# Modulated transformer block with Fourier mixing, local attention and expert routing

A Trainium2 kernel in raw Bass, and a series of changes to it. Each change is traced through the code, then its result is given.

Weights stream in on the sync queue into a four-slot `raw` ring; the scalar engine makes a high part, the vector engine subtracts it for a low part, and the tensor engine multiplies with both, two 128-row tiles per unit. The phases follow one another: modulation and input projection, Fourier mixing, attention over eight heads with cached context, a gated merge, the output projection, then routing and rounds of experts. The pool queue loads constants and biases and stages each head into `st` and `cst`, two heads deep. All engines run their own streams inside one block, and counting semaphores order them: `lo_ready` and `unit_used` for weight units, and one per handed-over buffer, such as `pv_done`, `merged_ready` or `x1_ready`. Several counters start at `ONE`, so that the first use of a bank or buffer passes without a predecessor.

## The inputs

The reference program's inputs, by name, type and shape:

~~~text
x_prompt: float32 [1, 128, 2048]
x_sample: float32 [1, 128, 2048]
cache_k_ctx: float32 [1, 1, 128, 8, 128]
cache_v_ctx: float32 [1, 1, 128, 8, 128]
c: float32 [1, 2048]
c_ctx: float32 [2048]
norm1_g: float32 [1, 2048]
norm2_g: float32 [1, 2048]
w_ada: float32 [1, 2048, 12288]
b_ada: float32 [1, 12288]
w_in: float32 [1, 2048, 8192]
b_in: float32 [1, 8192]
w_fourier: float32 [1, 1024, 2048]
w_na_o: float32 [1, 1024, 2048]
rpb: float32 [1, 8, 15, 31]
w_out: float32 [1, 2048, 2048]
w_router_group: float32 [1, 2048, 4]
b_router_group: float32 [1, 4]
w_router_expert: float32 [1, 2048, 16]
b_router_expert: float32 [1, 16]
w_exp_gate: float32 [1, 16, 2048, 512]
w_exp_up: float32 [1, 16, 2048, 512]
w_exp_down: float32 [1, 16, 512, 2048]
final_norm_g: float32 [2048]
~~~

## The kernel

This version passes the check below. Parts that the changes do not touch are left out, as marked.

~~~python
from contextlib import ExitStack
import numpy as np
import concourse.bass as bass
from concourse import mybir
ALU = mybir.AluOpType
ACT = mybir.ActivationFunctionType
F32 = mybir.dt.float32
F32R = mybir.dt.float32r
X = mybir.AxisListType.X
P = 128
TOK = 128
NS = 2
D = 2048
KD = D // P
COL = 512
HEADS, HD = 8, 128
NA = HEADS * HD
FW, FG, FGD = 1024, 4, 256
KF = FW // P
GRID_W, ROWS, WIN = 64, 2, 16
NG, EPG, NE, EH = 4, 4, 16, 512
KE = EH // P
SCALE = float(HD) ** -0.5
EPS = 1e-6
LOAD_K, UNIT_K = 4, 2
RAW, AHEAD = 4, 4
CHUNK_UNITS = KD // UNIT_K
ONE = 1
C_ID = 0
C_DFTN = C_ID + P
C_DFTC = C_DFTN + 2 * TOK
C_MASK = C_DFTC + 2 * 2 * FGD
C_SEL = C_MASK + TOK
C_SELB = C_SEL + NS
C_FIRST = C_SELB + NS * P
C_ALL = C_FIRST + EPG
R_BEFORE = 0
R_ONES = R_BEFORE + TOK
R_SLOT = R_ONES + TOK
R_SUM = R_SLOT + 2 * 64
R_ALL = R_SUM + 64
CAP, PAIR = 64, 2
PAIRS = NE // PAIR
def shape_constants():
# ... lines 45 to 57 left out
    c[:, C_MASK:C_SEL] = np.where(np.tile(ok, (ROWS, ROWS)), 0.0, -1e30)
# ... lines 59 to 67 left out
def routing_constants():
    c = np.ones((P, R_ALL), np.float32)
    c[:, R_BEFORE:R_ONES] = np.triu(np.ones((TOK, TOK)), 1)
    c[:, R_SLOT:R_SUM] = np.tile(np.arange(CAP), 2)
    c[:, R_SUM:] = np.tile(np.eye(CAP), (2, 1))
    return c
class Tally:
    def __init__(self, engine, sem):
        self.engine, self.sem, self.base, self.n = engine, sem, 0, 0
    def mark(self, instruction):
        instruction.then_inc(self.sem, 1)
        self.n += 1
    def settle(self):
        self.engine.wait_ge(self.sem, self.base + self.n)
    def enter(self, i, per, first=0):
        self.start, self.per = self.base + self.n, per
        self.base, self.n = i * per + (self.start - first * per), 0
    def leave(self, count):
        assert self.n == self.per, (self.n, self.per)
        self.base, self.n = self.start + count * self.per, 0
def backbone_step(nc, x_prompt, x_sample, cache_k, cache_v, c, c_ctx, norm1_g, norm2_g, w_ada, b_ada,
# ... lines 89 to 104 left out
    NR = HEADS * 3
    skew = nc.dram_tensor("bias_rows", [GRID_W, NR, P], F32, kind="Internal")
    with ExitStack() as ctx:
        at = [16512]
        def region(size):
            at[0] += size
            return at[0] - size
        def place(name, shape, offset, dt=F32):
            return nc.alloc_sbuf_tensor_at(name, shape, dt, offset=offset).ap()
        def own(name, shape, dt=F32):
            size = 4 * int(np.prod(shape[1:]))
            return place(name, shape, region((size + 31) // 32 * 32), dt)
        def sem(name):
            return ctx.enter_context(nc.semaphore(name))
        KB = 1024
        h_hi = own("h_hi", [P, KD, NS, TOK], F32R)
        h_lo = own("h_lo", [P, KD, NS, TOK], F32R)
        H = 16512
# ... lines 123 to 125 left out
        A, F, B = region(32 * KB), region(32 * KB), region(16 * KB)
# ... lines 127 to 166 left out
        C = region((4 * C_ALL + 31) // 32 * 32)
# ... lines 168 to 194 left out
        bank = [ctx.enter_context(nc.psum_tensor(f"bank{i}", [P, COL], F32)) for i in range(8)]
# ... lines 196 to 232 left out
            sem("gather_done"), sem("xg_ready"), sem("gu_ready"), sem("guT_done"))
        key_moved, rounds_done, tail_step = sem("key_moved"), sem("rounds_done"), sem("tail_step")
        x2_ready, chunk_squares = sem("x2_ready"), sem("chunk_squares")
        pickd_ready, hid_split, hidT_ready = sem("pickd_ready"), sem("hid_split"), sem("hidT_ready")
        d_ready, scatter_done = sem("d_ready"), sem("scatter_done")
        y_added = sem("y_added")
        route_arg, route_exp = sem("route_arg"), sem("route_exp")
        gfin_in, ga2_done, y_ready, out_sent, kv_sent = (
            sem("gfin_in"), sem("ga2_done"), sem("y_ready"), sem("out_sent"), sem("kv_sent"))
        dve_step, act_step = sem("dve_step"), sem("act_step")
        U_ADA1 = 0
        U_PROJ = U_ADA1 + 8 * CHUNK_UNITS
        U_ATT = U_PROJ + 16 * CHUNK_UNITS
        U_MERGE = U_ATT + 8 * CHUNK_UNITS
        U_OUT = U_MERGE + 4 * 24
        U_MOE = U_OUT + 4 * CHUNK_UNITS
        U_ROUND = NE * 3 * CHUNK_UNITS
        FILLS = 4 + 8 * PAIRS
        DOWN = [(0, 0), (0, 1), (1, 0), (1, 1), (0, 2), (0, 3), (1, 2), (1, 3)]
# ... lines 252 to 260 left out
        def steps(engine, r, run):
            first = r * U_ROUND + U_MOE
            run("first", 0, r * PAIRS, first)
            with engine.Fori(1, PAIRS) as p:
                run("both", p, r * PAIRS + p, p * 48 + first - 16)
            run("last", PAIRS, r * PAIRS + PAIRS, first + U_ROUND - 16)
        SCATTER = {"first": {}, "both": {("gu", 0, 13): 0, ("gu", 1, 1): 1, ("gu", 1, 13): 2},
                   "last": {("dn", 3, 0): 0, ("dn", 4, 0): 1, ("dn", 7, 0): 2}}
        ADD = {"first": {}, "both": {("gu", 0, 14): 0, ("gu", 1, 2): 1, ("gu", 1, 14): 2},
               "last": {("dn", 3, 1): 0, ("dn", 4, 1): 1, ("dn", 7, 1): 2}}
        def round_count(engine):
            engine.wait_ge(rounds_ready, 1)
            return engine.value_load(rounds[0:1, 0:1], min_val=1, max_val=NS * TOK // CAP)
        block = ctx.enter_context(nc.Block())
        @block.sync
        def _(sp):
            def load(view, k0, col, first_load, j, wait=True):
                if wait:
                    sp.wait_ge(lo_ready, 2 * (first_load + j - RAW + 1))
                    sp.sem_inc(slots_freed, 1)
                sp.dma_start(raw[:, j % RAW], view[:, bass.ds(k0, LOAD_K), bass.ds(col, COL)]
                             ).then_inc(raw_landed[j % RAW], 16)
            def chunk(view, tiles, col, first_load, j, k0=0, wait=True):
                for n in range(tiles // LOAD_K):
                    load(view, k0 + LOAD_K * n, col, first_load, j + n, wait)
            chunk(ada_v, KD, 0, 0, 0, wait=False)
            with sp.Fori(1, 8) as i:
                chunk(ada_v, KD, i * COL, i * 4, 0)
            with sp.Fori(0, 4) as i:
                base = i * 16 + U_PROJ // 2
                chunk(ada_v, KD, i * COL + 2 * D, base, 0)
                chunk(in_v, KD, i * (2 * COL), base, 4)
                chunk(ada_v, KD, i * COL + 3 * D, base, 8)
                chunk(in_v, KD, i * (2 * COL) + COL, base, 12)
            with sp.Fori(0, 4) as i:
                base = i * 8 + U_ATT // 2
                chunk(ada_v, KD, i * COL + 4 * D, base, 0)
                chunk(ada_v, KD, i * COL + 5 * D, base, 4)
            with sp.Fori(0, 4) as i:
                base = i * 12 + U_MERGE // 2
                chunk(in_v, KD, i * COL + FW + 3 * NA, base, 0)
                chunk(in_v, KD, i * COL + FW + 3 * NA + D, base, 4)
                chunk(fo_v, KF, i * COL, base, 8)
                chunk(na_v, KF, i * COL, base, 10)
            with sp.Fori(0, 4) as i:
                chunk(out_v, KD, i * COL, i * 4 + U_OUT // 2, 0)
            def step_loads(mode, p, first_load, numbers):
                for n in numbers:
                    kind, a, b = sequence(mode)[2 * n]
                    if kind == "gu":
                        load((gate_v, up_v)[b // 8], (p * PAIR + a) * KD + b % 8 // 2 * LOAD_K, 0, first_load, n)
                    else:
                        x, col = DOWN[a]
                        load(down_v, (p * PAIR + x - PAIR) * KE, col * COL, first_load, n)
            step_loads("first", 0, U_MOE // 2, range(2))
            with sp.Fori(0, round_count(sp)) as r:
                base = r * (U_ROUND // 2) + U_MOE // 2
                step_loads("first", 0, base, range(2, 16))
                with sp.Fori(1, PAIRS) as p:
                    step_loads("both", p, p * 24 + base - 8, range(24))
                step_loads("last", PAIRS, base + U_ROUND // 2 - 8, range(8))
                step_loads("first", 0, base + U_ROUND // 2, range(2))
            for n in range(D // COL):
                for s in range(NS):
                    sp.wait_ge(y_ready, n * NS + s + 1)
                    sp.dma_start(y_v[s][:, n * COL:(n + 1) * COL],
                                 x1[:, s, n * COL:(n + 1) * COL]).then_inc(out_sent, 16)
            sp.wait_ge(out_sent, 16 * NS * (D // COL))
            sp.wait_ge(kv_sent, 32)
        @block.gpsimd
        def _(pool):
            nc.gpsimd.memset(rpbpad[:], 0.0).then_inc(pad_zero, 1)
            pool.dma_start(cst_all[:], constants).then_inc(consts_in, 16)
            pool.wait_ge(h_ready, 1)
            pool.wait_ge(pad_zero, 1)
            for h in range(HEADS):
                pool.dma_start(rpbpad[3 * h:3 * h + 3, 48:48 + 2 * WIN - 1], rpb[0, h, 6:9, :]).then_inc(rpb_in, 16)
            pool.dma_start(wr[:, :, 0:NG], rg_v).then_inc(router_in, 16)
            pool.dma_start(wr[:, :, NG:], re_v).then_inc(router_in, 16)
            pool.dma_start(br[:, 0:NG], b_rg[0].partition_broadcast(P)).then_inc(router_in, 16)
            pool.dma_start(br[:, NG:], b_re[0].partition_broadcast(P)).then_inc(router_in, 16)
            pool.wait_ge(rpb_in, 16 * HEADS)
            sk = skew.ap()
            pool.dma_start(sk.rearrange("c r j -> r c j"),
# ... lines 345 to 347 left out
            for r in range(ROWS):
                for kr in range(ROWS):
                    pool.dma_start(bias[r * GRID_W:(r + 1) * GRID_W, :, kr],
                                   bass.AP(sk.tensor, (1 - r + kr) * P + GRID_W - 1,
                                           [[NR * P - 1, GRID_W], [3 * P, HEADS], [1, GRID_W]])
                                   ).then_inc(bias_in, 16)
            def load_bin(col, j):
                pool.dma_start(bin_[:, j], b_in[0, bass.ds(col, COL)].partition_broadcast(P)
                               ).then_inc(bin_landed[j], 16)
            for j in range(2):
                load_bin(j * COL, j)
            with pool.Fori(0, 3) as i:
                for j in range(2):
                    pool.wait_ge(proj_evac, i * 2 + j + 1 + ONE)
                    load_bin(i * (2 * COL) + (2 + j) * COL, j)
            pool.wait_ge(proj_evac, 8 + ONE)
            for n, dst in enumerate((new_k, new_v)):
                pool.dma_start(dst.rearrange("a l t h d -> (a l t) (h d)"),
                               uqkv[:, 0, FW + (1 + n) * NA:FW + (2 + n) * NA]).then_inc(kv_sent, 16)
            heads = uqkv[:].rearrange("p s (c h d) -> p s c h d", c=4, h=HEADS)
            def stage(h, j):
                pool.dma_start(cst[:, j, 0:1], kc_v[:, bass.ds(h, 1), :]).then_inc(ctx_landed[j], 16)
                pool.dma_start(cst[:, j, 1:2], vc_v[:, bass.ds(h, 1), :]).then_inc(ctx_landed[j], 16)
                for s in range(NS):
                    copy = nc.gpsimd.tensor_copy(st[:, j, s].rearrange("p c (a d) -> p c a d", a=1), heads[:, s, 1:4, bass.ds(h, 1), :])
                copy.then_inc(head_staged, 1)
            pool.wait_ge(dft2_done, 4)
            for j in range(2):
                stage(j, j)
            pool.dma_start(cst_route[:], routing).then_inc(routing_in, 16)
            with pool.Fori(0, 3) as i:
                for j in range(2):
                    pool.wait_ge(pv_done, i * 2 + j + 1)
                    stage(i * 2 + 2 + j, j)
            load_col = FW + 3 * NA
            for j in range(2):
                load_bin(load_col + j * D, j)
            with pool.Fori(0, 3) as i:
                for j in range(2):
# ... lines 387 to 393 left out
            pool.dma_start(gfin[:], final_g.partition_broadcast(P)).then_inc(gfin_in, 16)
            pool.wait_ge(routing_in, 16)
            pool.wait_ge(skew_out, 16)
        @block.tensor
        def _(pe):
            def unit(n0, u, products):
                pe.wait_ge(lo_ready, n0 + u + 1)
                for t in range(UNIT_K):
                    last = products(t, w_hi[:, u % AHEAD, t], w_lo[:, u % AHEAD, t])
                last.then_inc(unit_used, 1)
                return last
            def ada_chunk(n0, u0, chunk):
                pe.wait_ge(ada_evac, chunk + ONE)
                for u in range(CHUNK_UNITS):
                    def products(t, wh, wl):
                        k = UNIT_K * u + t
                        lhs = cvec[:, 4 * k:4 * k + P]
                        nc.tensor.matmul(adaP[:], lhs, wh, start=k == 0, stop=False)
                        return nc.tensor.matmul(adaP[:], lhs, wl, start=False, stop=k == KD - 1)
                    unit(n0, u0 + u, products)
            def split_units(n0, u0, units, hi, lo, banks, k_all, between=None):
                for u in range(units):
                    if u == 2 and between:
                        between()
                    def products(t, wh, wl):
                        k = UNIT_K * u + t
                        for s in range(NS):
                            o = bank[banks[s]][:]
                            nc.tensor.matmul(o, hi[:, k, s], wh, start=k == 0, stop=False)
                            nc.tensor.matmul(o, hi[:, k, s], wl, start=False, stop=False)
                            last = nc.tensor.matmul(o, lo[:, k, s], wh, start=False, stop=k == k_all - 1)
                        return last
                    unit(n0, u0 + u, products)
            for starts_at_one in (modT_done, mT_done, scatter_done, pickT_done):
                pe.sem_inc(starts_at_one, ONE)
            pe.wait_ge(consts_in, 16)
            pe.wait_ge(rows_in, 16 * 4)
            nc.tensor.transpose(bank[0][:, 0:6 * KD], vecrows[:], ident[0:6 * KD, 0:6 * KD]).then_inc(vecT_done, 1)
            pe.wait_ge(cvec_ready, 1)
            def modT(n):
                pe.wait_ge(modrow_ready, n + 1)
                pe.wait_ge(modT_evac, n + ONE)
                for b in range(COL // P):
                    last = nc.tensor.matmul(modP[:, b * NS:(b + 1) * NS], modrow[0:4, b * P:(b + 1) * P],
                                            cst_all[0:4, C_SEL:C_SEL + NS], start=True, stop=True)
                last.then_inc(modT_done, 1)
# ... lines 440 to 442 left out
            def norm_transposes(x, n):
                pe.wait_ge(diag_ready, n)
                for b in range(8):
                    s, g = b % NS, b // NS
                    for j in range(4):
                        k = 4 * g + j
                        last = nc.tensor.matmul(bank[b][:, j * P:(j + 1) * P], x[:, s, k * P:(k + 1) * P],
                                                diag[:, s], start=True, stop=True)
                    last.then_inc(norm_done, 1)
            pe.wait_ge(ada_evac, 8 + ONE)
            pe.wait_ge(modT_evac, 8 + ONE)
            pe.wait_ge(vecT_ready, 1)
            norm_transposes(x0, 1)
            pe.wait_ge(h_ready, 8)
            with pe.Fori(0, 4) as i:
                n0 = i * (4 * CHUNK_UNITS) + U_PROJ
                for j in range(2):
                    ada_chunk(n0, 2 * j * CHUNK_UNITS, i * 2 + 8 + j)
                    pe.wait_ge(proj_evac, i * 2 + ONE)
                    split_units(n0, (2 * j + 1) * CHUNK_UNITS, CHUNK_UNITS, h_hi, h_lo, (2 * j, 2 * j + 1), KD)
                modT(i + 8)
            pe.wait_ge(proj_evac, 8 + ONE)
            pe.wait_ge(ada_evac, 16 + ONE)
            pe.wait_ge(modT_evac, 12 + ONE)
            pe.wait_ge(skew_out, 16)
            pe.wait_ge(wrs_ready, 1)
            for b in range(8):
                for s in range(NS):
                    last = nc.tensor.matmul(bank[b][:, s * 256:(s + 1) * 256], uqkv[:, s, b * P:(b + 1) * P],
                                            dftn, start=True, stop=True)
                last.then_inc(dft1_done, 1)
            pe.wait_ge(dft1_act, 4)
            pe.wait_ge(dft1_dve, 4)
            for o in range(4):
                hh, gp = o % 2, o // 2
                for n in range(4):
                    half, cs = n // 2, n % 2
                    last = nc.tensor.matmul(bank[o][:], dftc[:, half, cs, hh * P:(hh + 1) * P],
                                            fa[:, half, cs, 2 * gp:2 * gp + 2], start=n == 0, stop=n == 3)
                last.then_inc(dft2_done, 1)
            pe.wait_ge(dft2_lo, 4)
            def transpose_probs(h):
                pe.wait_ge(probs_ready, h + 1)
                for n in range(3):
                    last = nc.tensor.transpose(bank[3][:, n * P:(n + 1) * P], prb[:, n], ident)
                last.then_inc(prT_done, 1)
            def probs_values(h, j):
                pe.wait_ge(prT_ready, h + 1)
                pe.wait_ge(o_ready, h + ONE)
                nc.tensor.matmul(bank[4][:, 0:P], st[:, j, 0, 2], prT[:, 0], start=True, stop=True)
                nc.tensor.matmul(bank[4][:, P:2 * P], cst[:, j, 1], prT[:, 1], start=True, stop=False)
                nc.tensor.matmul(bank[4][:, P:2 * P], st[:, j, 1, 2], prT[:, 2],
                                 start=False, stop=True).then_inc(pv_done, 1)
            def head_pair(i, first):
                n0 = i * (2 * CHUNK_UNITS) + U_ATT
                for j in range(2):
                    h = i * 2 + j
                    pe.wait_ge(ada_evac, i * 2 + 16 + j + ONE)
                    for u in range(CHUNK_UNITS):
                        if u == 1:
                            pe.wait_ge(head_staged, h + 1)
                            pe.wait_ge(ctx_landed[j], (i + 1) * 32)
                            for n in range(4):
                                nc.tensor.transpose(bank[0][:, n * P:(n + 1) * P], st[:, j, n // 2, n % 2], ident)
                            nc.tensor.transpose(bank[1][:, 0:P], cst[:, j, 0], ident).then_inc(qk_done, 1)
                            if j or not first:
                                transpose_probs(h - 1)
                        if u == 3 and (j or not first):
                            probs_values(h - 1, 1 - j)
                        if u == 4:
                            pe.wait_ge(qkT_ready, h + 1)
                            pe.wait_ge(kcT_ready, h + 1)
                            nc.tensor.matmul(bank[2][:, 0:P], qkT[:, 0], qkT[:, 1], start=True, stop=True)
                            nc.tensor.matmul(bank[2][:, P:2 * P], qkT[:, 2], kcT[:], start=True, stop=True)
                            nc.tensor.matmul(bank[2][:, 2 * P:3 * P], qkT[:, 2], qkT[:, 3],
                                             start=True, stop=True).then_inc(scores_done, 1)
                        def products(t, wh, wl):
                            k = UNIT_K * u + t
                            lhs = cvec[:, 4 * k:4 * k + P]
                            nc.tensor.matmul(adaP[:], lhs, wh, start=k == 0, stop=False)
                            return nc.tensor.matmul(adaP[:], lhs, wl, start=False, stop=k == KD - 1)
                        unit(n0, j * CHUNK_UNITS + u, products)
                    if j == 0:
                        modT(i + 12)
            head_pair(0, True)
            with pe.Fori(1, HEADS // 2) as i:
                head_pair(i, False)
            transpose_probs(HEADS - 1)
            probs_values(HEADS - 1, 1)
            pe.wait_ge(ada_evac, 24 + ONE)
            pe.wait_ge(modT_evac, 16 + ONE)
            def merged_transposes(i):
                pe.wait_ge(merged_ready, i + 1)
                for s in range(NS):
                    for b in range(4):
                        last = nc.tensor.transpose(bank[4 + s][:, b * P:(b + 1) * P],
                                                   ma[:, s, b * P:(b + 1) * P], ident)
                    last.then_inc(mT_done, 1)
            def merge_chunk(i, first):
                n0 = i * 24 + U_MERGE
                split_units(n0, 0, 8, h_hi, h_lo, (0, 1), KD, None if first else lambda: merged_transposes(i - 1))
                split_units(n0, 8, 8, h_hi, h_lo, (2, 3), KD)
                pe.wait_ge(m_ready, i * 2 + ONE)
                pe.wait_ge(o_ready, HEADS + ONE)
                split_units(n0, 16, 4, f_hi, f_lo, (4, 5), KF)
                split_units(n0, 20, 4, o_hi, o_lo, (6, 7), KF)
            merge_chunk(0, True)
            with pe.Fori(1, D // COL) as i:
                merge_chunk(i, False)
            merged_transposes(D // COL - 1)
            pe.wait_ge(m_ready, 8 + ONE)
            with pe.Fori(0, 2) as i:
                for j in range(2):
                    n0 = i * 16 + U_OUT
                    pe.wait_ge(x1_ready, i * 2 + ONE)
                    for s in range(NS):
                        nc.tensor.matmul(bank[4 * j + 2 + s][:], cst_all[0:5, C_SELB + s * P:C_SELB + (s + 1) * P],
                                         garow[0:5, bass.ds(i * (2 * COL) + j * COL, COL)], start=True, stop=True)
                    split_units(n0, 8 * j, 8, m_hi, m_lo, (4 * j, 4 * j + 1), KD)
            pe.wait_ge(x1_ready, 4 + ONE)
            norm_transposes(x1, 2)
            for b in range(8):
                s = b % NS
                pe.wait_ge(h_ready, 8 + max(b + 1, NS))
                for k in range(b // NS * 4, b // NS * 4 + 4):
                    for part in (h_hi, h_lo):
                        last = nc.tensor.matmul(bank[s][:, 0:2 * (NG + NE)], part[:, k, s], wrs[:, k],
                                                start=k == 0 and part is h_hi, stop=k == KD - 1 and part is h_lo)
            last.then_inc(route_done, 1)
            for f in range(16):
                s, part, g = f // 8, f // 4 % 2, f % 4
                if f >= 6:
                    pe.wait_ge(back_act, f - 5)
                for j in range(4):
# ... lines 577 to 579 left out
            pe.wait_ge(chosen_ready, 1)
            pe.wait_ge(routing_in, 16)
            before, ones = cst_route[:, R_BEFORE:R_ONES], cst_route[:, R_ONES:R_SLOT]
            nc.tensor.matmul(bank[0][:, 0:NE], before, chosen[:, 0], start=True, stop=True)
# ... lines 584 to 597 left out
            R = round_count(pe)
            with pe.Fori(0, R) as r:
# ... lines 600 to 603 left out
                def run(mode, p, n, n0):
                    fill = r * FILLS + p * 8 + 4
                    def product(u, stationary, out, k, k_all):
                        def products(t, wh, wl):
                            lhs = stationary(k + t)
                            nc.tensor.matmul(out, lhs, wh, start=k + t == 0, stop=False)
                            return nc.tensor.matmul(out, lhs, wl, start=False, stop=k + t == k_all - 1)
                        unit(n0, u, products)
# ... lines 612 to 628 left out
                    for u, item in enumerate(sequence(mode)):
                        kind, a, b = item
                        if kind == "gu":
# ... lines 632 to 634 left out
                            if v % 8 == 0:
                                pe.wait_ge(gu_ready, n * 4 + (x + v // 8 if x else 0) + ONE)
                            if x == 0 and v == 8:
                                pe.wait_ge(slot_w_ready, n + ONE)
# ... lines 639 to 681 left out
            for n in range(D // COL):
                for s in range(NS):
                    nc.tensor.matmul(bank[NS * n + s][:], cst_all[32:37, C_SELB + s * P:C_SELB + (s + 1) * P],
                                     garow[32:37, n * COL:(n + 1) * COL], start=True, stop=True).then_inc(ga2_done, 1)
        @block.scalar
        def _(act):
            step = Tally(act, act_step)
            for starts_at_one in (ada_evac, gu_ready, xg_ready, slot_w_ready, pickT_ready):
                act.sem_inc(starts_at_one, ONE)
            def high(n0, u, wait=True):
                if u % 2 == 0:
                    slot = (u // 2) % RAW
# ... lines 694 to 698 left out
            def landed(n0, u):
                return n0 * 2 + 16 * (u // (2 * RAW) + 1)
            for s in range(NS):
                act.dma_start(ccol[:, s], (c_ctx, c)[s].rearrange("(p k) -> p k", k=KD) if s == 0
                              else c.rearrange("a (p k) -> p (a k)", k=KD)).then_inc(cond_in, 16)
            for s in range(NS):
                act.dma_start(x0[:, s], x_v[s]).then_inc(x_in, 16)
# ... lines 706 to 715 left out
            def root(col, n):
                act.wait_ge(var_ready, n)
                nc.scalar.activation(rms[:, col + 2:col + 4], rms[:, col:col + 2], ACT.Sqrt).then_inc(root_ready, 1)
            def sum_squares(x, col, n):
                for s in range(NS):
                    ins = nc.scalar.activation(squares[:], x[:, s], ACT.Square, accum_out=rms[:, col + s:col + s + 1])
                    if s == 0:
                        step.mark(ins)
                        step.settle()
                ins.then_inc(squares_done, 1)
                root(col, n)
            for u in range(AHEAD):
                high(0, u, wait=False)
            act.wait_ge(x_in, 64)
            sum_squares(x0, 0, 1)
            def evac_mod_rows(end, n):
                act.wait_ge(unit_used, end)
                act.wait_ge(modT_done, n + ONE)
                nc.scalar.activation(modrow[0:4], adaP[0:4, :], ACT.Copy).then_inc(modrow_ready, 1)
                act.wait_ge(modrow_ready, n + 1)
                act.sem_inc(ada_evac, 1)
            def evac_gate_rows(end, row, col):
                act.wait_ge(unit_used, end)
                nc.scalar.activation(garow[row:row + 4, bass.ds(col, COL)], adaP[0:4, :], ACT.Copy
                                     ).then_inc(ada_evac, 1)
# ... lines 741 to 744 left out
            def apply_norm(g, sh, n):
                act.wait_ge(mod_ready, n)
                for b in range(8):
                    s, kg = b % NS, b // NS
                    act.wait_ge(norm_done, 8 * (n - 1) + b + 1)
                    if b >= 2:
                        act.wait_ge(h_ready, 8 * (n - 1) + b - 1)
                    for j in range(4):
                        k = 4 * kg + j
                        ins = nc.scalar.activation(htmp[:, b % 2, j], bank[b][:, j * P:(j + 1) * P], ACT.Identity,
                                                   bias=mod[:, sh, k, s:s + 1], scale=mod[:, g, k, s:s + 1])
                    ins.then_inc(htmp_ready, 1)
            apply_norm(1, 0, 1)
            with act.Fori(0, 4) as i:
# ... lines 759 to 771 left out
            for o in range(4):
                hh, gp = o % 2, o // 2
                act.wait_ge(dft2_done, o + 1)
                nc.scalar.activation(f_hi[:, 4 * gp + hh:4 * gp + hh + 3:2], bank[o][:].rearrange("p (g s t) -> p g s t", g=2, s=2),
                                     ACT.Copy).then_inc(dft2_hi, 1)
            def evac_probs(h):
                act.wait_ge(prT_done, h + 1)
                nc.scalar.activation(prT[:].rearrange("p c t -> p (c t)"), bank[3][:, 0:3 * P], ACT.Copy
                                     ).then_inc(prT_ready, 1)
            def output_high(h):
                act.wait_ge(pv_done, h + 1)
                nc.scalar.activation(o_hi[:, bass.ds(h, 1)],
                                     bank[4][:, 0:2 * P].rearrange("p (a s t) -> p a s t", a=1, s=2), ACT.Copy
                                     ).then_inc(o_hi_ready, 1)
            def head_pair(i, first):
                n0 = i * (2 * CHUNK_UNITS) + U_ATT
                for j in range(2):
# ... lines 789 to 827 left out
            with act.Fori(0, 2) as i:
                for j in range(2):
# ... lines 830 to 833 left out
                    for s in range(NS):
                        ins = nc.scalar.activation(gab[:, j, s], bank[4 * j + 2 + s][:], ACT.Copy)
                    ins.then_inc(gab_ready, 1)
            act.wait_ge(x1_ready, 4 + ONE)
            sum_squares(x1, 4, 2)
            apply_norm(3, 2, 2)
# ... lines 840 to 847 left out
            def evac_gather(x, f, source, fill):
                act.wait_ge(gather_done, fill + 1)
                nc.scalar.activation(xg[:, x, 4 * f:4 * f + 4].rearrange("p k h c -> p (k h c)"), source[:],
                                     ACT.Copy).then_inc(xg_ready, 1)
# ... lines 852 to 856 left out
                    def silu(x):
                        act.wait_ge(guT_done, n * 2 + x + 1)
                        nc.scalar.activation(sgT[:].rearrange("p k c -> p (k c)"), bank[2][:, 0:256], ACT.Silu
                                             ).then_inc(silu_ready, 1)
# ... lines 861 to 891 left out
            for n in range(D // COL):
                cols = slice(n * COL, (n + 1) * COL)
                act.wait_ge(x2_ready, n + 1)
                for s in range(NS):
                    ins = nc.scalar.activation(ysum[:, s, cols], x1[:, s, cols], ACT.Square,
                                               accum_out=smx[:, NS * n + s:NS * n + s + 1])
                ins.then_inc(chunk_squares, 1)
            root(8, 3)
        @block.vector
        def _(dve):
# ... lines 902 to 905 left out
            def low(n0, u):
                dve.wait_ge(hi_ready, n0 + u + 1)
                r = raw[:, (u // 2) % RAW, (u % 2) * UNIT_K:(u % 2) * UNIT_K + UNIT_K]
                v.tensor_tensor(w_lo[:, u % AHEAD], r, w_hi[:, u % AHEAD].bitcast(F32), ALU.subtract
                                ).then_inc(lo_ready, 1)
            def chained(ins):
                step.mark(ins)
                step.settle()
# ... lines 914 to 916 left out
            chained(v.tensor_copy(parts[:, 0:2], csilu[:]))
            v.tensor_tensor(parts[:, 2:4], csilu[:], parts[:, 0:2].bitcast(F32), ALU.subtract).then_inc(cvec_ready, 1)
            for u in range(AHEAD):
                low(0, u)
            dve.wait_ge(vecT_done, 1)
            v.tensor_copy(vecT[:].rearrange("p v k -> p (v k)"), bank[0][:, 0:6 * KD]).then_inc(vecT_ready, 1)
            def inverse_rms(col, n):
                dve.wait_ge(squares_done, n)
                var, y, t = rms[:, col:col + 2], rms[:, col + 2:col + 4], rms[:, 12:14]
                v.tensor_scalar(var, var, 1.0 / D, EPS, ALU.mult, ALU.add).then_inc(var_ready, 1)
                dve.wait_ge(root_ready, n)
                chained(v.reciprocal(y, y))
# ... lines 929 to 937 left out
            def evac_modT(n):
                dve.wait_ge(modT_done, n + 1 + ONE)
                v.tensor_copy(modf[:, bass.ds(n * 4, 4)], modP[:, 0:4 * NS].rearrange("p (k s) -> p k s", s=NS)
                              ).then_inc(modT_evac, 1)
            modf = mod[:].rearrange("p v k s -> p (v k) s")
            def finish_mods(shift, scale, g, n):
                for s in range(NS):
                    v.tensor_tensor(mod[:, shift, :, s], mod[:, shift, :, s], vecT[:, shift], ALU.add)
                    chained(v.tensor_tensor(mod[:, scale, :, s], mod[:, scale, :, s], vecT[:, scale], ALU.add))
                    chained(v.scalar_tensor_tensor(out=mod[:, scale, :, s], in0=mod[:, scale, :, s], scalar=1.0,
                                                   in1=vecT[:, g], op0=ALU.add, op1=ALU.mult))
                dve.sem_inc(mod_ready, 1)
# ... lines 950 to 955 left out
            def split_h(n):
                for b in range(8):
# ... lines 958 to 961 left out
                    v.tensor_tensor(h_lo[:, 4 * kg:4 * kg + 4, s], htmp[:, b % 2], hi.bitcast(F32), ALU.subtract
                                    ).then_inc(h_ready, 1)
            split_h(1)
            with dve.Fori(0, 4) as i:
                n0 = i * (4 * CHUNK_UNITS) + U_PROJ
                for q in range(4):
                    for u in range(CHUNK_UNITS):
                        low(n0, q * CHUNK_UNITS + u + AHEAD)
                    if q % 2:
                        j = q // 2
                        dve.wait_ge(unit_used, n0 + (q + 1) * CHUNK_UNITS)
                        dve.wait_ge(bin_landed[j], i * 16 + 16)
                        for s in range(NS):
                            ins = v.tensor_tensor(uqkv[:, s, bass.ds(i * (2 * COL) + j * COL, COL)], bank[2 * j + s][:],
                                                  bin_[:, j], ALU.add)
                        ins.then_inc(proj_evac, 1)
                evac_modT(i + 8)
            dve.wait_ge(router_in, 64)
            chained(v.tensor_copy(wrs[:, :, 0], wr[:]))
            v.tensor_tensor(wrs[:, :, 1], wr[:], wrs[:, :, 0].bitcast(F32), ALU.subtract).then_inc(wrs_ready, 1)
            dve.wait_ge(bias_in, 16 * ROWS * ROWS)
            for h in range(HEADS):
                b = bias[:, h].rearrange("p r c -> p (r c)")
                ins = v.tensor_tensor(b, b, mask, ALU.add)
            chained(ins)
            for b in range(1, 8, 2):
                dve.wait_ge(dft1_done, b + 1)
                v.tensor_copy(fa[:, b % 2, :, b // 2].rearrange("p c s t -> p s c t"),
                              bank[b][:].rearrange("p (s c t) -> p s c t", s=2, c=2)).then_inc(dft1_dve, 1)
            for o in range(4):
                hh, gp = o % 2, o // 2
                dve.wait_ge(dft2_hi, o + 1)
                sl = slice(4 * gp + hh, 4 * gp + hh + 3, 2)
                v.tensor_tensor(f_lo[:, sl], bank[o][:].rearrange("p (g s t) -> p g s t", g=2, s=2),
                                f_hi[:, sl].bitcast(F32), ALU.subtract).then_inc(dft2_lo, 1)
            def output_low(h):
                dve.wait_ge(o_hi_ready, h + 1)
                v.tensor_tensor(o_lo[:, bass.ds(h, 1)], bank[4][:, 0:2 * P].rearrange("p (a s t) -> p a s t", a=1, s=2),
                                o_hi[:, bass.ds(h, 1)].bitcast(F32), ALU.subtract).then_inc(o_ready, 1)
            def head_pair(i, first):
                n0 = i * (2 * CHUNK_UNITS) + U_ATT
                for j in range(2):
                    h = i * 2 + j
                    for u in range(CHUNK_UNITS):
                        low(n0, j * CHUNK_UNITS + u + AHEAD)
# ... lines 1007 to 1040 left out
            with dve.Fori(0, 4) as i:
                step.enter(i, 2)
                n0 = i * 24 + U_MERGE
                for u in range(24):
                    low(n0, u + AHEAD)
                    if u in (7, 15):
# ... lines 1047 to 1052 left out
                        for s in range(NS):
                            ins = v.tensor_tensor(g[:, s], bank[2 * j + s][:], bin_[:, j], ALU.add)
                        ins.then_inc(gate_pre, 1)
                    if u in (19, 23):
                        j = u // 23
# ... lines 1058 to 1062 left out
                        chained(ins)
                v.tensor_tensor(ma[:], ma[:], mb[:], ALU.add).then_inc(merged_ready, 1)
                for s in range(NS):
                    dve.wait_ge(m_hi_ready, i * 2 + s + 1)
                    v.tensor_tensor(m_lo[:, bass.ds(i * 4, 4), s], bank[4 + s][:].rearrange("p (k t) -> p k t", k=4),
                                    m_hi[:, bass.ds(i * 4, 4), s].bitcast(F32), ALU.subtract).then_inc(m_ready, 1)
            step.leave(4)
            dve.wait_ge(x1_in, 32)
            with dve.Fori(0, 2) as i:
                step.enter(i, 2)
                for j in range(2):
# ... lines 1074 to 1081 left out
                    xs = x1[:, :, bass.ds(i * (2 * COL) + j * COL, COL)]
                    v.tensor_tensor(xs, xs, t2[:, j], ALU.add).then_inc(x1_ready, 1)
            step.leave(2)
            inverse_rms(4, 2)
# ... lines 1086 to 1089 left out
            def exponential(n):
                dve.sem_inc(route_arg, 1)
                dve.wait_ge(route_exp, n + 1)
            def across(x, shape):
                return x.to_broadcast([P] + shape)
            def pick_first(values, best, one_hot):
                chained(v.tensor_reduce(best, values, X, ALU.max))
                chained(v.tensor_tensor(one_hot, values, across(best.unsqueeze(2), [NS, 4]), ALU.is_equal))
                chained(v.tensor_tensor(one_hot, one_hot, across(first.unsqueeze(1), [NS, 4]), ALU.mult))
                chained(v.tensor_reduce(top, one_hot, X, ALU.max))
                chained(v.tensor_tensor(one_hot, one_hot, across(top.unsqueeze(2), [NS, 4]), ALU.is_equal))
            def column(at, width=1):
                c = rt[:, at:at + NS * width]
                return c if width == 1 else c.rearrange("p (s e) -> p s e", s=NS)
# ... lines 1104 to 1156 left out
            def build_pick(p, x):
                for s in range(NS):
                    ins = v.tensor_scalar(pick_[:, x, s], slots[:, 0], key[:, s, bass.ds(p * PAIR + x, 1)], None, ALU.is_equal)
                ins.then_inc(pick_ready, 1)
            R = round_count(dve)
            with dve.Fori(0, R) as r:
                build_pick(0, 0)
                build_pick(0, 1)
                def run(mode, p, n, n0):
                    if mode != "first":
                        dve.wait_ge(y_added, n * 4 - 4 + ONE)
                    def add(c):
                        dve.wait_ge(scatter_done, n * 4 - 4 + c + 1 + ONE)
                        for s in range(NS):
                            ys = ysum[:, s, c * COL:(c + 1) * COL]
                            ins = v.tensor_tensor(ys, ys, bank[5 + s][:], ALU.add)
                        ins.then_inc(y_added, 1)
                    def hidden(x):
                        dve.wait_ge(silu_ready, n * 2 + x + 1)
                        v.tensor_tensor(hidf[:, x].rearrange("p k c -> p (k c)"), bank[2][:, 256:512],
                                        sgT[:].rearrange("p k c -> p (k c)"), ALU.mult).then_inc(hid_ready, 1)
                    for u, item in enumerate(sequence(mode)):
# ... lines 1179 to 1182 left out
                        if item == ("gu", 1, 10):
                            dve.wait_ge(pickT_done, n + ONE)
                            for x in range(PAIR):
                                for s in range(NS):
                                    ins = v.tensor_scalar(pickd[:, x, s], slots, key[:, s, bass.ds(p * PAIR + x, 1)],
                                                          None, ALU.is_equal)
                            ins.then_inc(pickd_ready, 1)
                        if item == ("gu", 1, 3):
                            hidden(0)
# ... lines 1192 to 1204 left out
                dve.wait_ge(pick_ready, r * (2 * PAIRS + 2) + 2 * PAIRS + 2)
                v.tensor_scalar(key[:], key[:], -float(CAP), None, ALU.add).then_inc(key_moved, 1)
                dve.wait_ge(key_moved, r + 1)
            dve.wait_ge(y_added, R * (4 * PAIRS) + ONE)
# ... lines 1209 to 1227 left out
_INS = ["x_prompt", "x_sample", "cache_k_ctx", "cache_v_ctx", "c", "c_ctx", "norm1_g", "norm2_g", "w_ada", "b_ada",
        "w_in", "b_in", "w_fourier", "w_na_o", "rpb", "w_out", "w_router_group", "b_router_group",
        "w_router_expert", "b_router_expert", "w_exp_gate", "w_exp_up", "w_exp_down", "final_norm_g"]
_OUTS = [(1, TOK, D), (1, TOK, D), (1, 1, TOK, HEADS, HD), (1, 1, TOK, HEADS, HD)]
def kernel(**inputs):
# ... lines 1233 to 1236 left out
    for name in _INS:
        a = np.ascontiguousarray(inputs[name])
        arrays[f"in_{name}"] = a
        args.append(nc.dram_tensor(f"in_{name}", a.shape, mybir.dt.from_np(a.dtype), kind="ExternalInput").ap())
    for name, a in (("shape_constants", shape_constants()), ("routing_constants", routing_constants())):
        arrays[name] = a
        args.append(nc.dram_tensor(name, a.shape, F32, kind="ExternalInput").ap())
    for i, shape in enumerate(_OUTS):
        args.append(nc.dram_tensor(f"out_{i}", shape, F32, kind="ExternalOutput").ap())
# ... lines 1246 to 1249 left out
~~~

## The check

Each version is built for the chip and then run in the instruction-level simulator with its race detector on. The run must end, and the outputs must be finite and agree with the reference within bounds. A version can fail by a data race (a PSUM bank conflict among them), a semaphore race, a deadlock, NaN or inf, wrong values, a read of memory that it has not written, or a refusal by the build. The simulator fills memory that was never written with NaN and refuses most reads of bytes that still belong to an earlier tile.

## Change 1, to the kernel above

~~~diff
--- before.py
+++ after.py
@@ -366,11 +366,13 @@
                                uqkv[:, 0, FW + (1 + n) * NA:FW + (2 + n) * NA]).then_inc(kv_sent, 16)
             heads = uqkv[:].rearrange("p s (c h d) -> p s c h d", c=4, h=HEADS)
             def stage(h, j):
-                pool.dma_start(cst[:, j, 0:1], kc_v[:, bass.ds(h, 1), :]).then_inc(ctx_landed[j], 16)
-                pool.dma_start(cst[:, j, 1:2], vc_v[:, bass.ds(h, 1), :]).then_inc(ctx_landed[j], 16)
                 for s in range(NS):
                     copy = nc.gpsimd.tensor_copy(st[:, j, s].rearrange("p c (a d) -> p c a d", a=1), heads[:, s, 1:4, bass.ds(h, 1), :])
                 copy.then_inc(head_staged, 1)
+                pool.dma_start(cst[:, j, 0:1], kc_v[:, bass.ds(h, 1), :]).then_inc(ctx_landed[j], 16)
+                pool.dma_start(cst[:, j, 1:2], vc_v[:, bass.ds(h, 1), :]).then_inc(ctx_landed[j], 16)
+            pool.wait_ge(dft2_done, 4)
+            pool.dma_start(cst_route[:], routing).then_inc(routing_in, 16)
             pool.wait_ge(dft2_done, 4)
             for j in range(2):
                 stage(j, j)
@@ -411,17 +413,15 @@
                         nc.tensor.matmul(adaP[:], lhs, wh, start=k == 0, stop=False)
                         return nc.tensor.matmul(adaP[:], lhs, wl, start=False, stop=k == KD - 1)
                     unit(n0, u0 + u, products)
-            def split_units(n0, u0, units, hi, lo, banks, k_all, between=None):
+            def split_units(n0, u0, units, hi, lo, banks, k_all, k0=0, done=None):
                 for u in range(units):
-                    if u == 2 and between:
-                        between()
                     def products(t, wh, wl):
                         k = UNIT_K * u + t
                         for s in range(NS):
                             o = bank[banks[s]][:]
-                            nc.tensor.matmul(o, hi[:, k, s], wh, start=k == 0, stop=False)
-                            nc.tensor.matmul(o, hi[:, k, s], wl, start=False, stop=False)
-                            last = nc.tensor.matmul(o, lo[:, k, s], wh, start=False, stop=k == k_all - 1)
+                            nc.tensor.matmul(o, hi[:, k0 + k, s], wh, start=k == 0, stop=False)
+                            nc.tensor.matmul(o, hi[:, k0 + k, s], wl, start=False, stop=False)
+                            last = nc.tensor.matmul(o, lo[:, k0 + k, s], wh, start=False, stop=k == k_all - 1)
                         return last
                     unit(n0, u0 + u, products)
             for starts_at_one in (modT_done, mT_done, scatter_done, pickT_done):
@@ -531,25 +531,20 @@
             probs_values(HEADS - 1, 1)
             pe.wait_ge(ada_evac, 24 + ONE)
             pe.wait_ge(modT_evac, 16 + ONE)
-            def merged_transposes(i):
+            with pe.Fori(0, 4) as i:
+                n0 = i * 24 + U_MERGE
+                split_units(n0, 0, 8, h_hi, h_lo, (0, 1), KD)
+                split_units(n0, 8, 8, h_hi, h_lo, (2, 3), KD)
+                pe.wait_ge(m_ready, i * 2 + ONE)
+                pe.wait_ge(o_ready, HEADS + ONE)
+                split_units(n0, 16, 4, f_hi, f_lo, (4, 5), KF)
+                split_units(n0, 20, 4, o_hi, o_lo, (6, 7), KF)
                 pe.wait_ge(merged_ready, i + 1)
                 for s in range(NS):
                     for b in range(4):
                         last = nc.tensor.transpose(bank[4 + s][:, b * P:(b + 1) * P],
                                                    ma[:, s, b * P:(b + 1) * P], ident)
                     last.then_inc(mT_done, 1)
-            def merge_chunk(i, first):
-                n0 = i * 24 + U_MERGE
-                split_units(n0, 0, 8, h_hi, h_lo, (0, 1), KD, None if first else lambda: merged_transposes(i - 1))
-                split_units(n0, 8, 8, h_hi, h_lo, (2, 3), KD)
-                pe.wait_ge(m_ready, i * 2 + ONE)
-                pe.wait_ge(o_ready, HEADS + ONE)
-                split_units(n0, 16, 4, f_hi, f_lo, (4, 5), KF)
-                split_units(n0, 20, 4, o_hi, o_lo, (6, 7), KF)
-            merge_chunk(0, True)
-            with pe.Fori(1, D // COL) as i:
-                merge_chunk(i, False)
-            merged_transposes(D // COL - 1)
             pe.wait_ge(m_ready, 8 + ONE)
             with pe.Fori(0, 2) as i:
                 for j in range(2):
~~~

The change issues `stage`'s copies before its loads, issues the `cst_route` load ahead of staging, and transposes `ma` at the end of each merge iteration instead of inside the next. Two things are to be checked: whether `merged_ready` can reach `i + 1` without any unit of the next iteration being consumed, and whether the bytes of `cst_route` have no remaining reader once `dft2_done` reaches 4.

In a merge trip the vector engine calls `low(n0, u + AHEAD)` up to relative unit 27 before the add that increments `merged_ready`. Units 24 to 27 belong to the next trip, or after the last trip to the output projection, and take the slots `u % AHEAD` that units 20 to 23 held. The tensor engine issues all 24 units of its trip before `pe.wait_ge(merged_ready, i + 1)`, so none of the next trip's units has to be consumed.

In the kernel `pool.wait_ge(dft2_done, 4)` is the last wait in front of the `cst_route` load, because the two `stage` calls in front of it contain no wait. The added load sits behind the same count, so it loses no wait.

The kernel's own `pool.dma_start(cst_route[:], routing).then_inc(routing_in, 16)` after the `stage(j, j)` loop is not deleted. Two loads now write the same 448 columns, with no wait on `routing_in` between them. The Trainium skill's page "DMA: Bandwidth & Descriptors" says that sharing a queue does not order two DMAs; only the completion semaphore does. The writes race. Their bytes are equal, but 16 on `routing_in` no longer pins one complete load.

Verdict: it fails with a data race.

Result: the version failed with a data race.

~~~text
RaceCondition: Single-core race (core 0)
WRITE(cst_route_95) without proper synchronization with prior op WRITE(cst_route_95) that updates routing_in to 16, but this WRITE only waited on routing_in >= 0. Both are SDMA packets (numbered per (queue, engine) ring, over the whole run, in the order their producers registered them): prior is packets on SWDGE queue 0 (qPoolDynamic) engines 0,1,2,3,4,5,6,7,8,9,10,11,12,13,14,15 (#28 on engine 0); current is packets on SWDGE queue 0 (qPoolDynamic) engines 0,1,2,3,4,5,6,7,8,9,10,11,12,13,14,15 (#33 on engine 0): same ring (engine 0), but no packet from #28 up to (not including) #33 carries DMB [cut]
[cut]
~~~

## Change 2, to the kernel above

~~~diff
--- before.py
+++ after.py
@@ -239,7 +239,7 @@
         route_arg, route_exp = sem("route_arg"), sem("route_exp")
         gfin_in, ga2_done, y_ready, out_sent, kv_sent = (
             sem("gfin_in"), sem("ga2_done"), sem("y_ready"), sem("out_sent"), sem("kv_sent"))
-        dve_step, act_step = sem("dve_step"), sem("act_step")
+        dve_step, act_step, pool_step = sem("dve_step"), sem("act_step"), sem("pool_step")
         U_ADA1 = 0
         U_PROJ = U_ADA1 + 8 * CHUNK_UNITS
         U_ATT = U_PROJ + 16 * CHUNK_UNITS
@@ -411,17 +411,15 @@
                         nc.tensor.matmul(adaP[:], lhs, wh, start=k == 0, stop=False)
                         return nc.tensor.matmul(adaP[:], lhs, wl, start=False, stop=k == KD - 1)
                     unit(n0, u0 + u, products)
-            def split_units(n0, u0, units, hi, lo, banks, k_all, between=None):
+            def split_units(n0, u0, units, hi, lo, banks, k_all, k0=0, done=None):
                 for u in range(units):
-                    if u == 2 and between:
-                        between()
                     def products(t, wh, wl):
                         k = UNIT_K * u + t
                         for s in range(NS):
                             o = bank[banks[s]][:]
-                            nc.tensor.matmul(o, hi[:, k, s], wh, start=k == 0, stop=False)
-                            nc.tensor.matmul(o, hi[:, k, s], wl, start=False, stop=False)
-                            last = nc.tensor.matmul(o, lo[:, k, s], wh, start=False, stop=k == k_all - 1)
+                            nc.tensor.matmul(o, hi[:, k0 + k, s], wh, start=k == 0, stop=False)
+                            nc.tensor.matmul(o, hi[:, k0 + k, s], wl, start=False, stop=False)
+                            last = nc.tensor.matmul(o, lo[:, k0 + k, s], wh, start=False, stop=k == k_all - 1)
                         return last
                     unit(n0, u0 + u, products)
             for starts_at_one in (modT_done, mT_done, scatter_done, pickT_done):
@@ -531,25 +529,20 @@
             probs_values(HEADS - 1, 1)
             pe.wait_ge(ada_evac, 24 + ONE)
             pe.wait_ge(modT_evac, 16 + ONE)
-            def merged_transposes(i):
+            with pe.Fori(0, 4) as i:
+                n0 = i * 24 + U_MERGE
+                split_units(n0, 0, 8, h_hi, h_lo, (0, 1), KD)
+                split_units(n0, 8, 8, h_hi, h_lo, (2, 3), KD)
+                pe.wait_ge(m_ready, i * 2 + ONE)
+                pe.wait_ge(o_ready, HEADS + ONE)
+                split_units(n0, 16, 4, f_hi, f_lo, (4, 5), KF)
+                split_units(n0, 20, 4, o_hi, o_lo, (6, 7), KF)
                 pe.wait_ge(merged_ready, i + 1)
                 for s in range(NS):
                     for b in range(4):
                         last = nc.tensor.transpose(bank[4 + s][:, b * P:(b + 1) * P],
                                                    ma[:, s, b * P:(b + 1) * P], ident)
                     last.then_inc(mT_done, 1)
-            def merge_chunk(i, first):
-                n0 = i * 24 + U_MERGE
-                split_units(n0, 0, 8, h_hi, h_lo, (0, 1), KD, None if first else lambda: merged_transposes(i - 1))
-                split_units(n0, 8, 8, h_hi, h_lo, (2, 3), KD)
-                pe.wait_ge(m_ready, i * 2 + ONE)
-                pe.wait_ge(o_ready, HEADS + ONE)
-                split_units(n0, 16, 4, f_hi, f_lo, (4, 5), KF)
-                split_units(n0, 20, 4, o_hi, o_lo, (6, 7), KF)
-            merge_chunk(0, True)
-            with pe.Fori(1, D // COL) as i:
-                merge_chunk(i, False)
-            merged_transposes(D // COL - 1)
             pe.wait_ge(m_ready, 8 + ONE)
             with pe.Fori(0, 2) as i:
                 for j in range(2):
~~~

The change declares a semaphore `pool_step`, gives `split_units` the parameters `k0` and `done` in place of `between`, and transposes `ma` at the end of each merge iteration. Two things are to be checked: whether `merged_ready` can reach `i + 1` without any unit of the next iteration being consumed, and whether `bank[4]` and `bank[5]` have been read out before the transposes write them.

In a merge trip the vector engine calls `low(n0, u + AHEAD)` for `u` from 0 to 23, then issues the add into `ma` that increments `merged_ready`. The last call handles relative unit 27, so units 24 to 27 are prepared first. They take the slots `u % AHEAD` that units 20 to 23 held, and the tensor engine issues all 24 units before `pe.wait_ge(merged_ready, i + 1)`. Four units of the next trip (after the last trip, of the output projection) are prepared, none is consumed, and the wait is met.

Units 16 to 19 fill banks 4 and 5. `ma` and `mb` carry the gated contents of banks 4 to 7; the branch `if u in (19, 23)` ends in `chained(ins)`, which waits for its own completion, and the add comes after both. So `merged_ready` at `i + 1` means that the banks have been read.

The transposed values are read before `m_ready` rises, twice per trip, and `pe.wait_ge(m_ready, i * 2 + ONE)` keeps the next trip's units 16 to 19 behind that. `k0` stays 0; `done` and `pool_step` have no user.

Verdict: it passes the check.

Result: the version passed the check.

## Change 3, on top of change 2

~~~diff
--- before.py
+++ after.py
@@ -329,6 +329,7 @@
             sp.wait_ge(kv_sent, 32)
         @block.gpsimd
         def _(pool):
+            step = Tally(pool, pool_step)
             nc.gpsimd.memset(rpbpad[:], 0.0).then_inc(pad_zero, 1)
             pool.dma_start(cst_all[:], constants).then_inc(consts_in, 16)
             pool.wait_ge(h_ready, 1)
@@ -366,15 +367,16 @@
                                uqkv[:, 0, FW + (1 + n) * NA:FW + (2 + n) * NA]).then_inc(kv_sent, 16)
             heads = uqkv[:].rearrange("p s (c h d) -> p s c h d", c=4, h=HEADS)
             def stage(h, j):
-                pool.dma_start(cst[:, j, 0:1], kc_v[:, bass.ds(h, 1), :]).then_inc(ctx_landed[j], 16)
-                pool.dma_start(cst[:, j, 1:2], vc_v[:, bass.ds(h, 1), :]).then_inc(ctx_landed[j], 16)
                 for s in range(NS):
                     copy = nc.gpsimd.tensor_copy(st[:, j, s].rearrange("p c (a d) -> p c a d", a=1), heads[:, s, 1:4, bass.ds(h, 1), :])
                 copy.then_inc(head_staged, 1)
+                pool.dma_start(cst[:, j, 0:1], kc_v[:, bass.ds(h, 1), :]).then_inc(ctx_landed[j], 16)
+                pool.dma_start(cst[:, j, 1:2], vc_v[:, bass.ds(h, 1), :]).then_inc(ctx_landed[j], 16)
+            pool.wait_ge(dft2_done, 4)
+            pool.dma_start(cst_route[:], routing).then_inc(routing_in, 16)
             pool.wait_ge(dft2_done, 4)
             for j in range(2):
                 stage(j, j)
-            pool.dma_start(cst_route[:], routing).then_inc(routing_in, 16)
             with pool.Fori(0, 3) as i:
                 for j in range(2):
                     pool.wait_ge(pv_done, i * 2 + j + 1)
@@ -456,7 +458,7 @@
                 n0 = i * (4 * CHUNK_UNITS) + U_PROJ
                 for j in range(2):
                     ada_chunk(n0, 2 * j * CHUNK_UNITS, i * 2 + 8 + j)
-                    pe.wait_ge(proj_evac, i * 2 + ONE)
+                    pe.wait_ge(proj_evac, i * 2 + j - j + ONE)
                     split_units(n0, (2 * j + 1) * CHUNK_UNITS, CHUNK_UNITS, h_hi, h_lo, (2 * j, 2 * j + 1), KD)
                 modT(i + 8)
             pe.wait_ge(proj_evac, 8 + ONE)
@@ -514,6 +516,8 @@
                             nc.tensor.matmul(bank[2][:, P:2 * P], qkT[:, 2], kcT[:], start=True, stop=True)
                             nc.tensor.matmul(bank[2][:, 2 * P:3 * P], qkT[:, 2], qkT[:, 3],
                                              start=True, stop=True).then_inc(scores_done, 1)
+                            if j or not first:
+                                probs_values(h - 1, 1 - j)
                         def products(t, wh, wl):
                             k = UNIT_K * u + t
                             lhs = cvec[:, 4 * k:4 * k + P]
@@ -547,7 +551,7 @@
             with pe.Fori(0, 2) as i:
                 for j in range(2):
                     n0 = i * 16 + U_OUT
-                    pe.wait_ge(x1_ready, i * 2 + ONE)
+                    pe.wait_ge(x1_ready, i * 2 + j - j + ONE)
                     for s in range(NS):
                         nc.tensor.matmul(bank[4 * j + 2 + s][:], cst_all[0:5, C_SELB + s * P:C_SELB + (s + 1) * P],
                                          garow[0:5, bass.ds(i * (2 * COL) + j * COL, COL)], start=True, stop=True)
~~~

The change issues `stage`'s copies before its loads, moves the `cst_route` load ahead of staging, rewrites two wait thresholds, and adds a `probs_values` call after the score products at `u == 4`. Two things are to be checked: whether the bytes of `cst_route` are free once `dft2_done` reaches 4, and whether `pv_done` rises once per head, as the waits in `output_high` and before `stage` count it.

In the version it starts from, `pool.wait_ge(dft2_done, 4)` is the last wait in front of the `cst_route` load, since the two `stage` calls in front of it contain no wait. `dft2_done` rises once per `o`, four times. The diff deletes the later load, so a single load remains behind the same count and `routing_in` ends at 16. This place holds.

`probs_values(h - 1, 1 - j)` still stands at `u == 3`, and the added call at `u == 4` repeats it with the same arguments. Each call ends in `.then_inc(pv_done, 1)`, so `pv_done` rises twice for each of heads 0 to 6. In `head_pair(0, True)` at `j = 1` the first call takes it to 1. That meets `pool.wait_ge(pv_done, i * 2 + j + 1)` at `i = 0`, `j = 0`, and `stage(2, 0)` copies head 2 into `st[:, 0]`.

The tensor engine still has unit 3, the score products and the second call to issue, whose first matmul reads `st[:, 0, 0, 2]`. No line orders the copy against that read, which is a data race. `output_high(1)`, which waits for 2, is released wrongly too, but one count later.

Verdict: it fails with a data race.

Result: the version failed with a data race.

~~~text
RaceCondition: Single-core race (core 0)
WRITE(st_76) without proper synchronization with prior op READ(st_76) which is PE instruction #1468, but this WRITE is only synchronized with PE instructions through #1460.
Prior Instruction I-1933 :  PE Matmult wait:S[o_ready]>=1 out=[dt.float32@bank4_set:[[512, 128], [1, 128]]] in=[dt.float32@prT_82_set:[[384, 128], [1, 128]], dt.float32@st_76_set+256:[[1536, 128], [1, 128]]] start_tensor_calc=True stop_tensor_calc=True tile_size=(128, 128) tile_position=(0, 0) 
Current Instruction I-1204 :  PL TensorCopy out=[dt.float32@st_76_set:[[1536, 128], [1, 384]]] in=[dt.float32@uqkv_55_set:R[Pool_tmp_1213][[8192, 128], [1024, 3], [1, 128]]] 
~~~

## Change 4, on top of change 2

~~~diff
--- before.py
+++ after.py
@@ -329,6 +329,7 @@
             sp.wait_ge(kv_sent, 32)
         @block.gpsimd
         def _(pool):
+            step = Tally(pool, pool_step)
             nc.gpsimd.memset(rpbpad[:], 0.0).then_inc(pad_zero, 1)
             pool.dma_start(cst_all[:], constants).then_inc(consts_in, 16)
             pool.wait_ge(h_ready, 1)
@@ -371,10 +372,13 @@
                 for s in range(NS):
                     copy = nc.gpsimd.tensor_copy(st[:, j, s].rearrange("p c (a d) -> p c a d", a=1), heads[:, s, 1:4, bass.ds(h, 1), :])
                 copy.then_inc(head_staged, 1)
+                pool.dma_start(cst[:, j, 0:1], kc_v[:, bass.ds(h, 1), :]).then_inc(ctx_landed[j], 16)
+                pool.dma_start(cst[:, j, 1:2], vc_v[:, bass.ds(h, 1), :]).then_inc(ctx_landed[j], 16)
+            pool.wait_ge(dft2_done, 4)
+            pool.dma_start(cst_route[:], routing).then_inc(routing_in, 16)
             pool.wait_ge(dft2_done, 4)
             for j in range(2):
                 stage(j, j)
-            pool.dma_start(cst_route[:], routing).then_inc(routing_in, 16)
             with pool.Fori(0, 3) as i:
                 for j in range(2):
                     pool.wait_ge(pv_done, i * 2 + j + 1)
@@ -505,8 +509,6 @@
                             nc.tensor.transpose(bank[1][:, 0:P], cst[:, j, 0], ident).then_inc(qk_done, 1)
                             if j or not first:
                                 transpose_probs(h - 1)
-                        if u == 3 and (j or not first):
-                            probs_values(h - 1, 1 - j)
                         if u == 4:
                             pe.wait_ge(qkT_ready, h + 1)
                             pe.wait_ge(kcT_ready, h + 1)
@@ -514,6 +516,8 @@
                             nc.tensor.matmul(bank[2][:, P:2 * P], qkT[:, 2], kcT[:], start=True, stop=True)
                             nc.tensor.matmul(bank[2][:, 2 * P:3 * P], qkT[:, 2], qkT[:, 3],
                                              start=True, stop=True).then_inc(scores_done, 1)
+                            if j or not first:
+                                probs_values(h - 1, 1 - j)
                         def products(t, wh, wl):
                             k = UNIT_K * u + t
                             lhs = cvec[:, 4 * k:4 * k + P]
@@ -547,7 +551,7 @@
             with pe.Fori(0, 2) as i:
                 for j in range(2):
                     n0 = i * 16 + U_OUT
-                    pe.wait_ge(x1_ready, i * 2 + ONE)
+                    pe.wait_ge(x1_ready, i * 2 + j - j + ONE)
                     for s in range(NS):
                         nc.tensor.matmul(bank[4 * j + 2 + s][:], cst_all[0:5, C_SELB + s * P:C_SELB + (s + 1) * P],
                                          garow[0:5, bass.ds(i * (2 * COL) + j * COL, COL)], start=True, stop=True)
~~~

The change adds a pair of `cst` loads after the copies in `stage`, issues the `cst_route` load before staging, and moves `probs_values` behind the score products. Two things are to be checked: whether `qkT_ready` and `kcT_ready` can advance before the previous head's `pv_done`, and whether `ctx_landed[j]` at `(i + 1) * 32` means that every load into `cst[:, j]` for that head has landed.

The transposes at `u == 1` that feed `qkT` and `kcT` wait on `head_staged` and `ctx_landed[j]`. The moved `probs_values` call stands under `if j or not first:`, which is false for head 0. Its new place behind the score products can therefore matter only from head 1 on, while head 0 cannot pass its own waits before `stage(0, 0)` has issued its first two loads and its copies.

`stage` keeps its two loads at the top, and the diff adds the same two below the copies. `stage(0, 0)` thus writes `cst[:, 0, 0:1]` twice and `cst[:, 0, 1:2]` twice, with no wait on `ctx_landed[0]` between. By the Trainium skill's page "DMA: Bandwidth & Descriptors", the same queue does not order two DMAs' writes. The repeated writes race in the first `stage` call.

The repeated writes carry equal bytes, but the count is wrong as well. Each `stage` adds 4 x 16 = 64 against a threshold of `(i + 1) * 32`, so head 2's threshold of 64 is already filled by head 0. That comes two heads later, so the double write is met first.

Verdict: it fails with a data race.

Result: the version failed with a data race.

~~~text
RaceCondition: Single-core race (core 0)
WRITE(cst_77) without proper synchronization with prior op WRITE(cst_77) that updates ctx_landed0 to 16, but this WRITE only waited on ctx_landed0 >= 0. Both are SDMA packets (numbered per (queue, engine) ring, over the whole run, in the order their producers registered them): prior is packets on SWDGE queue 0 (qPoolDynamic) engines 0,1,2,3,4,5,6,7,8,9,10,11,12,13,14,15 (#29 on engine 0); current is packets on SWDGE queue 0 (qPoolDynamic) engines 0,1,2,3,4,5,6,7,8,9,10,11,12,13,14,15 (#31 on engine 0): same ring (engine 0), but no packet from #29 up to (not including) #31 carries DMB or WB, an [cut]
[cut]
~~~
